# A change to a kernel

A Trainium2 kernel in raw Bass. Each change is traced through the code before it is run; then its result is given, and at the end why.

## The inputs

From the reference program:

~~~python
D_MODEL = 1024
BATCH = 1
SEQ = 256
DEPTH = 2
DEC_BATCH = 8
DEC_SEQ = 8
PAST_LEN = 1024
PAGE_SIZE = 128
D_MIX = D_MODEL
D_A = D_MIX // 2
H_A = 4
DV_A = D_A // H_A
DQK_A = DV_A // 2
D_B = D_MIX - D_A
H_B = 4
DK_B = D_B // H_B
DV_B = D_B // H_B
CONV_W = 4
CHUNK = 64
Q_BLOCK = 128
D_FF = 2816
N_EXPERTS = 8
TOP_K = 2
D_FF_E = 2816
ALPHA = (2 * DEPTH) ** 0.25
BETA_INIT = (8 * DEPTH) ** -0.25
LN_EPS = 1e-5
N_DENSE = (DEPTH + 1) // 2
N_MOE = DEPTH // 2
A_Q = 2 * H_A * DQK_A
A_K = 2 * H_A * DQK_A
A_V = H_A * DV_A
B_QKV = 3 * D_B
B_BETA = H_B
B_DECAY = H_B
B_GATE = D_B
D_IN = A_Q + A_K + A_V + B_QKV + B_BETA + B_DECAY + B_GATE
SPLIT_IDX = (A_Q, A_Q + A_K, A_Q + A_K + A_V, A_Q + A_K + A_V + B_QKV,
             A_Q + A_K + A_V + B_QKV + B_BETA, A_Q + A_K + A_V + B_QKV + B_BETA + B_DECAY)
kernel_name = 'hymba_diffattn_gdn_deepnorm_adaln_step'
~~~

The reference program's inputs, by name, type and shape:

~~~text
x_prompt: float32 [1, 256, 1024]
x_sample: float32 [8, 8, 1024]
cache_k: float32 [2, 80, 128, 4, 128]
cache_v: float32 [2, 80, 128, 4, 128]
state_conv: float32 [2, 8, 3, 1536]
state_delta: float32 [2, 8, 4, 128, 128]
page_table: int32 [8, 8]
c_prompt: float32 [1, 1024]
c_sample: float32 [8, 1024]
w_in: float32 [2, 1024, 3592]
w_out: float32 [2, 1024, 1024]
lam_params: float32 [2, 4, 64]
subln_a: float32 [2, 128]
conv_w: float32 [2, 4, 1536]
a_log: float32 [2, 4]
dt_bias: float32 [2, 4]
norm_b: float32 [2, 128]
ada_w: float32 [2, 1024, 6144]
ada_b: float32 [2, 6144]
ln1_g: float32 [2, 1024]
ln1_b: float32 [2, 1024]
ln2_g: float32 [2, 1024]
ln2_b: float32 [2, 1024]
dense_w_up: float32 [1, 1024, 5632]
dense_w_down: float32 [1, 2816, 1024]
moe_router: float32 [1, 1024, 8]
moe_router_b: float32 [1, 8]
moe_w_up: float32 [1, 8, 1024, 5632]
moe_w_down: float32 [1, 8, 2816, 1024]
~~~

## The kernel

This version passes the check below. Parts that the changes do not touch are left out, as marked.

~~~python
from contextlib import ExitStack
import math
import numpy as np
import concourse.bass as bass
from concourse import mybir
ALU = mybir.AluOpType
ACT = mybir.ActivationFunctionType
AX = mybir.AxisListType
F32 = mybir.dt.float32
I32 = mybir.dt.int32
P = 128
D = 1024
KT = D // P
SEQ = 256
NSEQ = 8
DSEQ = 8
NS = NSEQ * DSEQ
NTOK = SEQ + NS
DEPTH = 2
H = 4
DQK = 64
PAST = 1024
PAGE = 128
NPG = PAST // PAGE
NPOOL = 80
FF = 2816
FT = FF // P
NE = 8
CW = 4
D_IN = 3592
PB = 3 + SEQ + NSEQ * (3 + DSEQ) + 1
ALPHA = (2 * DEPTH) ** 0.25
LN_EPS = 1e-5
NEG = -1e30
LAM_INIT = [0.8 - 0.6 * math.exp(-0.3 * l) for l in range(DEPTH)]
SLOPE = [2.0 ** (-8.0 * (h + 1) / H) for h in range(H)]
LEVELS = [1, 2, 4, 8, 16, 32, 64]
TILES = [(0, 128), (128, 128), (256, 64)]
RING = 6
CH = 256
ADA_W = 2 * D
ADA_LATE = 2 * KT
WIN_COLS = [0, 256, 512, 768] + [1536 + 256 * j for j in range(6)] + [3080, 3336]
N_WIN = len(WIN_COLS)
N_VO = [6 + ADA_LATE + KT, 6 + ADA_LATE]
UP = FF // CH
DN_ROWS = [(0, 8), (8, 8), (16, 6)]
MLP_CH = 2 * UP + 4 * len(DN_ROWS)
MLP_POS = 36
POS_WIN = [KT, KT + N_WIN + N_VO[0] + MLP_POS]
POS_VO = [p + N_WIN for p in POS_WIN]
POS_MLP = [p + n for p, n in zip(POS_VO, N_VO)]
POS_ADA = [p + 2 for p in POS_VO]
POS_WO = [p + ADA_LATE for p in POS_ADA]
POS_NEXT = POS_WO[0] + 4
C_ID, C_TRI, C_TRIS, C_SAME, C_LEV = 0, 128, 256, 320, 384
C_SEQM = C_LEV + 7 * 128
C_LOW = C_SEQM + 8
C_ROW = C_LOW + 64
C_IOTA = C_ROW + 3
C_GRP = C_IOTA + NTOK
C_PAIR = C_GRP + 9
C_KQ = C_PAIR + 64
C_QV = C_KQ + 64
C_LIM = C_QV + 17
C_ADD = C_LIM + 9
NC = C_ADD + 9
# ... lines 68 to 76 stand in the diff
BGROUPS = [(512 * c, 512) for c in range(5)] + [(2560, 256)]
STAGES = [(0, 5, 6), (1, 4, 7), (2, 3)]
N_ST = len(STAGES)
ST_POS = [0, 108, 216]
XN = 512
BLOCKS = XN // P
LAYOUTS = [[((0, 224), (224, 32), (256, 32)), ((0, 320), (320, 32), (352, 32)),
            ((0, 224), (320, 128), (224, 96)), ((0, 320), (320, 96), (416, 96))],
           [((0, 200), (256, 64), (224, 32)), ((0, 320), (320, 64), (384, 32)), ((0, 224), (320, 128), (224, 96))],
           [((0, 96), (96, 96)), ((0, 128), (128, 128)), ((0, 224), (224, 160))]]
PARTS = [[(64, 2, 0, 0), (32, 4, 64, 64)], [(64, 2, 128, 0), (32, 4, 96, 64)]]
TALL = [[(0, 128, 0), (128, 96, 2)], [(0, 32, 0), (32, 128, 2)]]
SIDE = 36
def up_turn(x, j):
    return 6 * (j // 2) + j % 2 if x == 0 else 6 * (j // 4) + 2 + j % 4
def down_turn(x, d):
    return 72 + up_turn(x, d)
def columns(segments):
    return max(c0 + n for c0, n in segments)
def blocks_of(segments):
    return -(-columns(segments) // P)
def groups_of(n):
    return P // n if n in (32, 64) else 1
def row_pieces(c0, n):
    reach = {0: 128, 32: 32, 64: 64, 96: 32}
    out, at = [], 0
    while at < n:
        d = (c0 + at) % P
        m = min(reach[d], reach[at % P], n - at)
        out.append(((c0 + at) // P, d, at, m))
        at += m
    return out
def constant_tables():
    c = np.zeros((P, NC), np.float32)
    j, i = np.arange(P)[:, None], np.arange(P)[None, :]
    c[:, C_ID:C_ID + P] = j == i
    c[:, C_TRI:C_TRI + P] = j <= i
    js, is_ = j[:NS], i[:, :NS]
    c[:NS, C_TRIS:C_TRIS + NS] = (js <= is_) & (js // DSEQ == is_ // DSEQ)
    c[:NS, C_SAME:C_SAME + NS] = js // DSEQ == is_ // DSEQ
    for n, s in enumerate(LEVELS):
        c[:, C_LEV + n * P:C_LEV + (n + 1) * P] = (i // (2 * s) == j // (2 * s)) & (i % (2 * s) >= s) & (j % (2 * s) < s)
    c[:NS, C_SEQM:C_SEQM + 8] = np.arange(NS)[:, None] // DSEQ == np.arange(8)[None, :]
    e, f = np.arange(8)[:, None], np.arange(8)[None, :]
    c[:, C_LOW:C_LOW + 64] = (f < e).astype(np.float32).reshape(1, 64)
    row = np.arange(P)
    rh, ra, rm, rt = row // 32, (row // 16) % 2, (row // 8) % 2, row % 8
    c[:, C_ROW] = [SLOPE[h] for h in rh]
    c[:, C_ROW + 1] = rm == 0
    c[:, C_ROW + 2] = rm == 1
    c[:, C_GRP:C_GRP + 9] = (row % 32)[:, None] == np.arange(9)[None, :]
    for a in range(2):
        c[:, C_PAIR + 32 * a:C_PAIR + 32 * (a + 1)] = (ra == a)[:, None] & ((8 * rh + rt)[:, None] == np.arange(32)[None, :])
    c[:, C_KQ:C_KQ + 64] = (row % 32 < 16)[:, None] & ((32 * ((row // 8) % 2) + 8 * rh + rt)[:, None] == np.arange(64)[None, :])
    c[:, C_IOTA:C_IOTA + NTOK] = np.arange(1, NTOK + 1)[None, :]
    limits = [(0, 224, 1), (5, 32, 2), (5, 32, 0), (1, 200, 1), (4, 64, 2), (7, 32, 2), (2, 96, 1), (2, 128, 1), (2, 128, 0)]
    c[:, C_QV:C_QV + 17] = list(range(8)) + [r for r, _, _ in limits]
    c[:, C_LIM:C_LIM + 9] = [n for _, n, _ in limits]
    c[:, C_ADD:C_ADD + 9] = [w for _, _, w in limits]
    dp = np.full((P, 2, SEQ), NEG, np.float32)
    for qt in range(2):
        q, k = qt * P + np.arange(P)[:, None], np.arange(SEQ)[None, :]
        dp[:, qt] = np.where(q >= k, k - q, NEG)
# ... lines 140 to 160 left out
def trunk_kernel(nc, x_p, x_s, cache_k, cache_v, st_conv, st_delta, ptab, c_p, c_s, w_in, w_out, lam_p,
# ... lines 162 to 164 left out
    with ExitStack() as ctx:
# ... lines 166 to 169 left out
        ps = ctx.enter_context(nc.psum_tensor("ps", [P, 8, 512], F32))
# ... lines 171 to 201 left out
        onesm = sb("onesm", [P, P])
# ... lines 203 to 216 left out
        pt_sb = sb("pt_sb", [1, NSEQ * NPG], I32)
        rowb = mixT[:, :, :].rearrange("p k t -> p (k t)")[0:27, 0:3 * 512]
        ctmp = sb("ctmp", [P, 2, NTOK])
# ... lines 220 to 240 left out
        km0, km1, km2, km3, sG2, oG2, vn2, rr2, rT2 = [cut(512) for _ in range(9)]
        rv = cut(2 * NTOK).rearrange("p (a t) -> p a t", a=2)
# ... lines 243 to 253 left out
        LM1 = ctmp[:, :, :].rearrange("p a t -> p (a t)")[:, 0:512]
# ... lines 255 to 263 left out
        rTs, rrs, vns, oGs = (X0, X0, rT2), (LM0, LT1, rr2), (PP0, PP1, vn2), (XT0, XT1, oG2)
# ... lines 265 to 351 left out
        s_sTd = sem("s_probsT_last")
# ... lines 353 to 358 left out
        s_os = sem("attn_summed")
        s_or = sem("attn_rstd")
# ... lines 361 to 366 left out
        s_unit = sem("prompt_tile_product_taken")
# ... lines 368 to 373 left out
        s_gr = sem("g_r")
# ... lines 375 to 488 left out
        def _(sp):
# ... lines 490 to 516 left out
            for l in range(DEPTH):
# ... lines 518 to 538 left out
                def v_pages(s):
                    numbers = [sp.value_load(pt_sb[0:1, bass.ds(s * NPG + p, 1)], min_val=0, max_val=NPOOL - 1) for p in range(NPG)]
                    for p, pg in enumerate(numbers):
                        if l or not isinstance(s, int) or s:
                            sp.wait_ge(s_vd, 64 * l + s * NPG + p - 7)
# ... lines 544 to 548 left out
                for s in range(NSEQ):
                    sp.wait_ge(s_vd, 64 * l + (NSEQ - 2) * NPG + s + 1)
# ... lines 551 to 603 left out
        def _(pool):
            nc.gpsimd.memset(onesm[:], 1.0).then_inc(s_ones, 1)
# ... lines 606 to 617 left out
            for l in range(DEPTH):
# ... lines 619 to 622 left out
                def pages(s):
                    numbers = [pool.value_load(pt_sb[0:1, bass.ds(s * NPG + p, 1)], min_val=0, max_val=NPOOL - 1) for p in range(NPG)]
                    for p, pg in enumerate(numbers):
                        if not isinstance(s, int) or s > 0 or l > 0:
                            pool.wait_ge(s_kt, 64 * l + s * NPG + p - 7)
# ... lines 628 to 643 left out
                numbers = [pool.value_load(pt_sb[0:1, bass.ds((NSEQ - 1) * NPG + p, 1)], min_val=0, max_val=NPOOL - 1) for p in range(NPG)]
# ... lines 645 to 662 left out
        def _(pe):
# ... lines 664 to 685 left out
            def fill(n, b):
                for _ in range(n):
                    mm(ps[:, b, 0:P], onesm[:], mean1[:], start=True, stop=True)
# ... lines 689 to 927 left out
            def two_experts(segs, i):
# ... lines 929 to 1002 left out
                fill(10, 7)
# ... lines 1004 to 1014 left out
            fill(24, 7)
# ... lines 1016 to 1046 left out
            for l in range(DEPTH):
# ... lines 1048 to 1055 left out
                fill(10, 3)
# ... lines 1057 to 1076 left out
                def l2_sums(b):
# ... lines 1078 to 1082 left out
                    for o in range(2):
                        m = mm(ps[:, 6 + o, 0:NTOK], onesm[:], ctmp[:, o, :], start=True, stop=True)
# ... lines 1085 to 1154 left out
                def score_page(i, n):
                    g = NPAIR * l + i
                    a, p = n // NPG, n % NPG
                    if n == 0:
                        turn_key(i, 0)
                    if n + 1 < 2 * NPG:
# ... lines 1161 to 1177 left out
                def turn_probs(i):
# ... lines 1179 to 1184 left out
                    for p in range(NPG):
                        tr(ps[:, 5 + p // 4, (p % 4) * P:(p % 4 + 1) * P], scb[:, 0, p * P:(p + 1) * P], ident)
                    tr(ps[0:64, 4, P:2 * P], scb[:, 0, PAST:PAST + NS], ident).then_inc(s_sT, 1)
                def value_page(i, n):
                    g = NPAIR * l + i
                    a, p = n // NPG, n % NPG
                    if n == 0:
                        pe.wait_ge(s_sTc, g + 1)
                        pe.wait_ge(s_sTd, g + 1)
# ... lines 1194 to 1203 left out
                    if p == NPG - 1:
# ... lines 1205 to 1214 left out
                def tile_sets():
# ... lines 1216 to 1220 left out
                    def gate_rows(k, T):
# ... lines 1222 to 1224 left out
                        mm(ps[:, 4, 388:392], onesm[:], gcol, start=True, stop=True)
# ... lines 1226 to 1233 left out
                    def keys_by(k, T, f0):
                        begin(k)
                        c0 = P * T
                        for h in range(H):
                            m = mm(unit(h), pB[:, 4 + h, c0:c0 + P], pB[:, f0 + h, c0:c0 + P], start=True, stop=True)
                        m.then_inc(s_uw, 1)
                    def turned(k, src):
                        begin(k)
                        for h in range(H):
                            m = tr(unit(h), src[:, h, :], ident)
                        m.then_inc(s_uw, 1)
                    def product(k, a, b):
                        begin(k)
                        for h in range(H):
                            m = mm(unit(h), a[:, h, :], b[:, h, :], start=True, stop=True)
                        m.then_inc(s_uw, 1)
                    pe.wait_ge(*mods(l, 1))
                    pe.wait_ge(s_bt, l + 1)
                    pe.wait_ge(s_l2d, 4 * (l + 1))
                    for T in range(2):
                        gate_rows(2 * T, T)
                        yield
                        beta_rows(2 * T + 1, T)
                        yield
                    for T in range(2):
                        keys_by(4 + 3 * T, T, 4)
                        yield
                        keys_by(5 + 3 * T, T, 0)
                        yield
                        turned(6 + 3 * T, pB[:, 4:8, P * T:P * (T + 1)])
                        yield
                    X, XT, LM, PP = [[c3(PREP[T][i], P) for T in range(2)] for i in (9, 3, 8, 10)]
                    for T in range(2):
                        pe.wait_ge(s_lm, 17 * l + T + 1)
                        turned(10 + T, LM[T])
                        yield
                    for v in range(1, 7):
                        k = 6 + 6 * v
                        for T in range(2):
                            pe.wait_ge(s_lm, 17 * l + 2 * v + T + 1)
                            product(k + T, LM[T], X[T])
                            yield
                        for T in range(2 if v < 6 else 0):
                            product(k + 2 + T, XT[T], PP[T])
                            yield
                        for T in range(2):
                            product(k + (4 if v < 6 else 2) + T, PP[T], XT[T])
                            yield
                    rr, vn = [[c3(t[T], P) for T in range(2)] for t in (rrs, vns)]
                    QK, kd = [[c3(PREP[T][i], P) for T in range(2)] for i in (2, 5)]
                    LM2_, X2_, XT2_, PP2_ = [c3(PREP[2][i], NS)[0:NS] for i in (8, 9, 3, 10)]
                    def half(h, n=NS):
                        return ps[0:n, 7, h * NS:(h + 1) * NS]
                    def norm_sum(k, T):
                        begin(k)
                        pe.wait_ge(s_goq, 3 * l + T + 1)
                        mm(ps[:, 7, :], onesm[:], sGs[T], start=True, stop=True).then_inc(s_uw, 1)
                    def small_level(k, v):
                        begin(k)
                        pe.wait_ge(s_lm, 17 * l + 15 + v)
                        for h in range(H):
                            m = mm(half(h), LM2_[:, h, :], X2_[:, h, :], start=True, stop=True)
                        m.then_inc(s_uw, 1)
                    pe.wait_ge(s_gRc, 3 * l + 1)
# ... lines 1298 to 1303 stand in the diff
                    mm(ps[0:NS, 6, 388:392], same, gcol, start=True, stop=True)
                    for h in range(H):
                        mm(half(h, P), gcol[:, h:h + 1].to_broadcast([NS, P]), triT, start=True, stop=True)
                    for h in range(H):
                        m = mm(half(H + h, P), small[0:NS, 44 + h:45 + h].to_broadcast([NS, P]), ident[0:NS, 0:NS], start=True, stop=True)
                    m.then_inc(s_uw, 1)
                    yield
                    product(48, XT[0], rr[0])
                    yield
                    begin(49)
                    kS, qS = pB[:, 4:8, SEQ:NTOK], pB[:, 0:4, SEQ:NTOK]
                    for h in range(H):
                        mm(half(h), kS[:, h, :], kS[:, h, :], start=True, stop=True)
                    for h in range(H):
                        m = mm(half(H + h), kS[:, h, :], qS[:, h, :], start=True, stop=True)
                    m.then_inc(s_uw, 1)
                    yield
                    product(50, kd[0], vn[0])
                    yield
                    product(51, vn[0], QK[0])
                    yield
                    product(52, Sp, pB[:, 4:8, P:2 * P])
                    yield
                    begin(53)
                    pe.wait_ge(s_lm, 17 * l + 15)
                    for h in range(H):
                        m = tr(half(h), LM2_[:, h, :], ident[0:NS, 0:NS])
                    m.then_inc(s_uw, 1)
                    yield
                    pe.wait_ge(s_gRc, 3 * l + 2)
                    turned(54, c3(rTs[1], P))
                    yield
                    small_level(55, 1)
                    yield
                    product(56, XT[1], rr[1])
                    yield
                    norm_sum(57, 0)
                    yield
                    begin(58)
                    for h in range(H):
                        mm(half(h), XT2_[:, h, :], PP2_[:, h, :], start=True, stop=True)
                    for h in range(H):
                        m = mm(half(H + h), PP2_[:, h, :], XT2_[:, h, :], start=True, stop=True)
                    m.then_inc(s_uw, 1)
                    yield
                    begin(59)
                    for h in range(H):
                        mm(unit(h), vn[1][:, h, :], QK[1][:, h, :], start=True, stop=False)
                        m = mm(unit(h), Sp[:, h, :], c3(qd1, P)[:, h, :], start=False, stop=True)
                    m.then_inc(s_uw, 1)
                    yield
                    small_level(60, 2)
                    yield
                    product(61, kd[1], vn[1])
                    yield
                    begin(62)
                    for h in range(H):
                        m = mm(half(h), PP2_[:, h, :], XT2_[:, h, :], start=True, stop=True)
                    m.then_inc(s_uw, 1)
                    yield
                    begin(63)
                    for h in range(H):
                        m = tr(ps[0:NS, 7, h * P:(h + 1) * P], kS[:, h, :], ident)
                    m.then_inc(s_uw, 1)
                    yield
                    norm_sum(64, 1)
                    yield
                sets = tile_sets()
                def step():
                    next(sets, None)
                for n in range(2 * NPG):
                    score_page(0, n)
                    if n == 2 * NPG - 1:
                        score_new(0)
                    if n in LEAD_SETS:
                        step()
                for i in range(NPAIR - 1):
                    for j in range(2 * NPG + LEAD + 2):
                        if j >= LEAD + 2:
                            value_page(i, j - LEAD - 2)
                        if j < 2 * NPG:
                            score_page(i + 1, j)
                        if j == 2 * NPG - 1:
                            score_new(i + 1)
                        if j in PAIR_SETS:
                            step()
                        if j == 1 and i:
                            turn_out(i - 1)
                        if j == LEAD - 1:
                            turn_probs(i)
                def state_rows(b):
                    pe.wait_ge(s_kq, l + 1)
                    pe.wait_ge(s_S0[b], 64 * (l + 1))
                    for h in range(H):
                        for s in range(4 * b, 4 * b + 4):
                            g = 32 * (s % 4)
                            m = mm(ps[g:g + 32, 1 + b, h * P:(h + 1) * P],
                                   kqp[:, h, s:s + 2, :].rearrange("p s j -> p (s j)"), Ss[:, s, h, :], start=True, stop=True)
                    m.then_inc(s_kqS, 1)
                turn_out(NPAIR - 2)
                turn_probs(NPAIR - 1)
                for n in range(2 * NPG):
                    value_page(NPAIR - 1, n)
                    if n in LAST_SETS:
                        step()
                    if n == 13:
                        state_rows(0)
                state_rows(1)
                turn_out(NPAIR - 1)
                def attention_sum(g):
# ... lines 1414 to 1420 stand in the diff
                        pe.wait_ge(s_gSc, 32 * l + 8 * (h - 1))
                    for s in range(NSEQ):
                        m = mm(ps[:, 2 + 2 * (h % 2) + s // 4, (s % 4) * P:(s % 4 + 1) * P],
                               kdm[h % 2][s // 4][:, (s % 4) * P:(s % 4 + 1) * P],
# ... lines 1425 to 1431 stand in the diff
                    for b in range(2):
                        m = mm(ps[:, 0, h * P + 64 * b:h * P + 64 * b + 64], Rsb[:, 512 * b + h * P:512 * b + (h + 1) * P],
                               C[:, C_KQ:C_KQ + 64], start=True, stop=True)
# ... lines 1435 to 1463 stand in the diff
                    if c == 1:
                        state_update(2)
                        state_update(3)
                    if c >= 2:
                        pe.wait_ge(s_gSc, 32 * l + 8 * (c + 1))
                    w = take(POS_WO[l] + c)
                    two_tiles(w, WO_BANK[c], mixT).then_inc(s_chunk, 1)
                    if c:
                        ln_mean(4 * l + 1, (2 * c - 2, 2 * c - 1))
                def next_rows(ks):
                    if l == 0:
                        for k in ks:
                            ada_rows(1, 0, k, 6)
                ln(4 * l + 1, 6, lambda: next_rows((0,)))
                next_rows((1, 2, 3))
                if l:
                    fill(10, 3)
                ln(4 * l + 2, 0, lambda: next_rows((4,)))
                next_rows((5, 6, 7))
                if l:
                    fill(10, 3)
                if l == 0:
                    dense()
                else:
                    narrow(wr, 7, 2 * l + 1)
                    narrow_rows(DEPTH, 6).then_inc(s_rt, 1)
                    def token_rows(t):
                        c0, nt = TILES[t]
                        for k in range(KT):
                            m = tr(ps[0:nt, 2 * t + k // 4, (k % 4) * P:(k % 4 + 1) * P], hT[:, k, c0:c0 + nt], ident)
                        m.then_inc(s_hrT, 1)
                    token_rows(0)
                    pe.wait_ge(s_sel, 1)
                    for t, (c0, nt) in enumerate(TILES):
                        for u in range(t + 1):
                            nu = TILES[u][1]
                            mm(ps[0:nt, 7, 8 * t:8 * t + 8], onesm[0:nu, 0:nt] if u < t else tri[0:nt, 0:nt], route[0:nu, 0, u, 0:NE],
                               start=(u == 0), stop=(u == t))
                    for u, (c0, nu) in enumerate(TILES):
                        m = mm(ps[:, 7, 24:32], onesm[0:nu, :], route[0:nu, 0, u, 0:NE], start=(u == 0), stop=(u == 2))
                    m.then_inc(s_pos, 1)
                    token_rows(1)
                    token_rows(2)
                    fill(20, 6)
                    pe.wait_ge(s_hr, 4)
                    pe.wait_ge(s_route, 2)
                    for i in range(N_ST):
                        by_code(pe, i, lambda segs: (three_experts if i < 2 else two_experts)(segs, i))
                ln(4 * l + 3, 6 if l == 0 else 0)
                if l + 1 < DEPTH:
                    fill(10, 3)
            for k in range(KT):
                pe.wait_ge(s_lnin, KT * 8 + k + 1)
                for t, (c0, nt) in enumerate(TILES):
                    m = tr(ps[0:nt, 2 * t + k // 4, (k % 4) * P:(k % 4 + 1) * P], xT[:, k, c0:c0 + nt], ident)
                if k % 4 == 3:
                    m.then_inc(s_yT, 1)
        @block.scalar
        def _(act):
            A = nc.scalar.activation
            link = Chain(act, s_ca)
            def ln_exp_table():
                nc.scalar.preload_act_table_set("natural_log_exp_and_others")
# ... lines 1527 to 1548 left out
            def rinv(out, psum, scale, bias, last):
                act.wait_ge(*last)
                link(A(lnv[:, 0:psum.shape[-1]], psum, ACT.Ln, scale=scale, bias=cols[:, 1:2]))
                return A(out, lnv[:, 0:psum.shape[-1]], ACT.Exp, scale=-0.5, **({"bias": bias} if bias is not None else {}))
# ... lines 1553 to 1555 left out
            A(vecT[:, 0, 0:100], ps[:, 0, 0:100], ACT.Copy).then_inc(s_vec, 1)
            A(vecT[:, 1, 0:96], ps[:, 0, P:P + 96], ACT.Copy).then_inc(s_vec, 1)
            A(vecT[:, 2, 0:64], ps[:, 0, 2 * P:2 * P + 64], ACT.Copy).then_inc(s_vec, 1)
# ... lines 1559 to 1561 left out
            def mod_rows(l, q, bank):
# ... lines 1563 to 1565 left out
                A(mrow, ps[:, bank, :], ACT.Copy).then_inc(s_adE, 1)
            ln_stats(0)
            for l in range(DEPTH):
# ... lines 1569 to 1577 left out
                A(pBs[:, :, :, 0:3], ps[:, 7, 0:288].rearrange("p (f s r) -> p f s r", f=12, r=3), ACT.Copy).then_inc(s_histc, 1)
                def conv_silu(f):
                    act.wait_ge(s_conv, 12 * l + f + 1)
                    A(pB[:, f, 0:NTOK], ctmp[:, f % 2, :], ACT.Silu).then_inc(s_csil, 1)
                for c in range(N_WIN):
                    act.wait_ge(s_chunk, POS_WIN[l] + c + 1)
                    b = 2 * (c % 4)
                    if c < 4:
                        A(pA[:, 2 * c:2 * c + 2, :], ps[:, b:b + 2, 0:NTOK], ACT.Copy,
                          scale=DQK ** -0.5 if c < 2 else 1.0).then_inc(s_pev, 1)
                    elif c < 10:
                        f = 2 * (c - 4)
                        A(pB[:, f:f + 2, 3:3 + SEQ], ps[:, b:b + 2, 0:SEQ], ACT.Copy)
                        link(A(pBs[:, f:f + 2, :, 3:11], ps[:, b:b + 2, SEQ:NTOK].rearrange("p a (s r) -> p a s r", r=8), ACT.Copy))
                        A(tail[:, f:f + 2, 0:3], pB[:, f:f + 2, SEQ:SEQ + 3], ACT.Copy)
                        A(tail[:, f:f + 2, 3:27].rearrange("p f (s r) -> p f s r", r=3), pBs[:, f:f + 2, :, 8:11], ACT.Copy
# ... lines 1594 to 1602 left out
                for b in range(5):
                    if b < 4:
                        if b >= 1:
                            act.wait_ge(s_l2s, 4 * l + b)
                        A(ctmp[:], pB[:, 2 * b:2 * b + 2, 0:NTOK], ACT.Square).then_inc(s_l2q, 1)
# ... lines 1608 to 1619 left out
                for u in range(8):
# ... lines 1621 to 1637 left out
                    A(ptr[:, u % 2, 0:nk], ps[:, 4, 0:nk], ACT.Copy).then_inc(s_pTc, 1)
                    act.wait_ge(s_pV, 8 * l + u + 1)
                    A(oA[:, h, qt * P:(qt + 1) * P], ps[:, 5, 0:P], ACT.Copy).then_inc(s_pO, 1)
                act.wait_ge(s_ones, 10 + l + 1)
                def pair_q(i):
                    if l or not (isinstance(i, int) and i == 0):
                        act.wait_ge(s_sS, NPAIR * l + i)
                    for a in range(2):
                        for m_ in range(2):
                            r = slice(64 * m_, 64 * m_ + 64)
                            m = A(qbd[r, a, :, 16 * a + 8 * m_:16 * a + 8 * m_ + 8],
                                  pA[r, 0:H, bass.ds(SEQ + a * DSEQ + i * (2 * DSEQ), DSEQ)], ACT.Copy)
                    m.then_inc(s_qb, 1)
                def pair_k(i, ns):
                    g = NPAIR * l + i
                    for n in ns:
# ... lines 1654 to 1656 left out
                        A(ktb[:, n % 2, :], ps[:, n % 2, :], ACT.Copy).then_inc(s_ktA, 1)
# ... lines 1658 to 1660 left out
                def probs_out(i):
# ... lines 1662 to 1665 left out
                    A(ptb[:, 0:4, :], ps[:, 5, :].rearrange("p (a n) -> p a n", a=4), ACT.Copy).then_inc(s_sTc, 1)
                def rows_out(i, a):
# ... lines 1668 to 1670 left out
                    A(ob[:, a, :], ps[:, 4 + a, 256 - 256 * a:384 - 256 * a], ACT.Copy, scale=small[:, 111:112]).then_inc(s_ob, 1)
                def turned_out(i):
                    act.wait_ge(s_oT, NPAIR * l + i + 1)
                    A(oA[:, :, bass.ds(SEQ + i * (2 * DSEQ), 2 * DSEQ)].rearrange("p h (a t) -> p h a t", a=2),
                      ps[:, 6, 0:64].rearrange("p (a h t) -> p h a t", a=2, h=H), ACT.Copy).then_inc(s_sO, 1)
                def tile_sets():
# ... lines 1677 to 1680 left out
                    def copied(k, dst):
                        act.wait_ge(s_uw, N_SETS * l + k + 1)
                        A(dst, ps[:, 7, :], ACT.Copy).then_inc(s_unit, 1)
# ... lines 1684 to 1687 left out
                    def decayed_keys(k, T):
# ... lines 1689 to 1691 left out
                        for h in range(H):
                            m = A(c3(PREP[T][5], P)[:, h, :], ps[:, 7, h * P:(h + 1) * P], ACT.Copy, scale=small[:, b + 8 + h:b + 9 + h])
                        m.then_inc(s_unit, 1)
                    def small_copied(k):
                        act.wait_ge(s_uw, N_SETS * l + k + 1)
                        A(c3(PP2, NS)[0:NS], ps[0:NS, 7, 0:256].rearrange("p (h t) -> p h t", h=H), ACT.Copy).then_inc(s_unit, 1)
# ... lines 1698 to 1706 left out
                        decays(T)
                        yield
                    for T in range(2):
                        yield
                        yield
                        decayed_keys(6 + 3 * T, T)
                        yield
                    yield
                    yield
                    for v in range(1, 7):
                        for T in range(2):
                            copied(6 + 6 * v + T, PREP[T][10])
                            yield
                        for _ in range(4 if v < 6 else 2):
                            yield
                    copied(46, rrs[0])
                    yield
                    b = T_SUMS[2]
                    act.wait_ge(s_uw, N_SETS * l + 48)
                    act.wait_ge(s_gGc, 3 * l + 3)
                    A(Gb2, ps[:, 7, 0:256].rearrange("p (h t) -> p h t", h=H), ACT.Exp).then_inc(s_unit, 1)
                    A(QK2[0:NS], QK2[0:NS], ACT.Exp)
                    A(small[0:NS, b + 8:b + 12], small[0:NS, b + 8:b + 12], ACT.Exp).then_inc(s_gE, 1)
                    yield
                    copied(48, vns[0])
                    yield
                    yield
                    yield
                    copied(51, oGs[0])
                    act.wait_ge(s_unit, N_SETS * l + 52)
                    A(sGs[0], oGs[0], ACT.Square).then_inc(s_goq, 1)
                    yield
                    yield
                    yield
                    copied(54, rrs[1])
                    yield
                    small_copied(55)
                    yield
                    copied(56, vns[1])
                    yield
                    out_rstd(57, 0)
                    yield
                    yield
                    copied(59, oGs[1])
                    act.wait_ge(s_unit, N_SETS * l + 60)
                    A(sGs[1], oGs[1], ACT.Square).then_inc(s_goq, 1)
                    yield
                    small_copied(60)
                    yield
                    yield
                    yield
                    act.wait_ge(s_gE, 3 * l + 3)
                    act.wait_ge(s_uw, N_SETS * l + 64)
                    for h in range(H):
                        m = A(kd2[0:NS, h, :], ps[0:NS, 7, h * P:(h + 1) * P], ACT.Copy, scale=small[0:NS, b + 8 + h:b + 9 + h])
                    m.then_inc(s_unit, 1)
                    yield
                    out_rstd(64, 1)
                    yield
                sets = tile_sets()
                def step():
                    next(sets, None)
                pair_q(0)
# ... lines 1770 to 1776 stand in the diff
                    pair_k(i + 1, (0,))
                    for j in range(2 * NPG + LEAD + 2):
                        pair_k(i + 1, range(j + 1, min(j + 2, 2 * NPG)))
                        if j == 1 and i == 0:
                            pair_exp(0)
                        if j == LEAD + 1 + NPG:
                            rows_out(i, 0)
                        if j in PAIR_SETS:
                            step()
                        if j == 1 and i:
                            turned_out(i - 1)
                        if j == LEAD - 1:
                            probs_out(i)
                        if j == 2 * NPG + 1:
                            pair_exp(i + 1)
                    rows_out(i, 1)
                turned_out(NPAIR - 2)
                probs_out(NPAIR - 1)
                for n in range(2 * NPG):
                    if n == NPG - 1:
                        rows_out(NPAIR - 1, 0)
                    if n in LAST_SETS:
                        step()
                act.wait_ge(s_kqS, 2 * l + 1)
                A(Rsb[:, 0:512], ps[:, 1, :], ACT.Copy).then_inc(s_kqc, 1)
                rows_out(NPAIR - 1, 1)
                turned_out(NPAIR - 1)
                act.wait_ge(s_sO, NPAIR * (l + 1))
                act.wait_ge(s_unit, N_SETS * (l + 1))
                def square_out(h):
                    if h >= 2:
                        act.wait_ge(s_os, H * l + h - 1)
                    A(ctmp[:, h % 2, :], oA[:, h, :], ACT.Square).then_inc(s_oq, 1)
                def rinv_out(g):
# ... lines 1811 to 1822 stand in the diff
                square_out(0)
                square_out(1)
                rinv_out(0)
                square_out(2)
                rinv_out(1)
                right_rows()
                square_out(3)
                value_rows()
                rinv_out(2)
                act.wait_ge(s_goa, l + 1)
                A(sG2[:, 0:256].rearrange("p (h t) -> p h t", h=H), c3(oG2, NS), ACT.Square).then_inc(s_goq, 1)
                rinv_out(3)
                act.wait_ge(s_gos, l + 1)
                link(A(sG2[:, 0:256], ps[:, 7, 0:256], ACT.Ln, scale=1.0 / P, bias=cols[:, 1:2]))
                A(sG2[:, 0:256], sG2[:, 0:256], ACT.Exp, scale=-0.5).then_inc(s_gor, 1)
                ln_post(4 * l + 1, l, 0)
                ln_mod(4 * l + 2, l, 1)
                def silu(pos, e, n0, n, first):
                    for j in range(UP):
                        act.wait_ge(s_chunk, pos + 2 * j + 1 + e * MLP_POS)
                        if j >= 2 or not first:
                            act.wait_ge(s_ff, n0 + j - 1)
                        A(sil[:, j % 2, :, 0:n], ps[:, 4 * (j % 2):4 * (j % 2) + 2, 0:n], ACT.Silu).then_inc(s_sil, 1)
                def pack(segs, i):
                    N = columns(segs)
                    for k in range(KT):
                        act.wait_ge(s_xeT, KT * i + k + 1)
                        A(XEs[i][:, k, 0:N], ps[:, k, 0:N], ACT.Copy).then_inc(s_xe, 1)
                def silu_big(segs, c, i):
                    n = segs[0][1]
                    nt = BGROUPS[c][1] // P
                    act.wait_ge(s_bf, 6 * i + c)
                    act.wait_ge(*moe_done(i, up_turn(0, 4 * c + 1)))
                    if n <= 256:
                        m = A(silB[:, 0:nt, 0:n], ps[:, 0:nt // 2, :].rearrange("p b (u n) -> p (b u) n", u=2)[:, :, 0:n], ACT.Silu)
                    else:
                        for h in range(2):
                            m = A(silB[:, 0:nt, n // 2 * h:n // 2 * (h + 1)],
                                  ps[:, 2 * h:2 * h + nt // 2, :].rearrange("p b (u n) -> p (b u) n", u=2)[:, :, 0:n // 2], ACT.Silu)
                    m.then_inc(s_bs, 1)
                def silu_columns(dst, bank, G, c):
                    if G == 4 and c == 2:
                        A(dst[:, 0:P], ps[:, bank, 0:P], ACT.Silu)
                        return A(dst[0:64, P:2 * P], ps[0:64, bank, P:2 * P], ACT.Silu)
                    n = GROUPS[c][1] // G
                    return A(dst[:, 0:n], ps[:, bank, 0:n], ACT.Silu)
                def turned_columns(dst, bank, M, G, c):
                    if G == 4 and c == 2:
                        A(dst[:, 16:20, :], ps[:, bank, 0:P].rearrange("p (g t) -> p g t", g=4), ACT.Copy)
                        return A(dst[:, 20:22, :], ps[:, bank, P:P + 64].rearrange("p (g t) -> p g t", g=2), ACT.Copy)
                    J = GROUPS[c][1] // (G * P)
                    return A(dst[:, 8 * c:8 * c + G * J, :].rearrange("p (g j) t -> p j g t", g=G),
                             ps[:, bank, 0:J * P].rearrange("p (j g t) -> p j g t", j=J, g=G), ACT.Copy)
                def silu_small(segs, g, i):
                    M = segs[1 + g // 3][1]
                    G, c = groups_of(M), g % 3
                    act.wait_ge(s_sf, 6 * i + g)
                    act.wait_ge(*moe_done(i, up_turn(1, 8 * g + 3)))
                    if G == 1:
                        nt = GROUPS[c][1] // P
                        m = A(stores[g // 3][:, 8 * c:8 * c + nt, 0:M],
                              ps[:, 4:6, :].rearrange("p b (u n) -> p (b u) n", u=4)[:, 0:nt, 0:M], ACT.Silu)
                    else:
                        m = silu_columns(silS, 4, G, c)
# ... lines 1887 to 1895 left out
                def gate_rows(segs, banks, i):
                    per = 12 // blocks_of(segs)
                    for r in range(blocks_of(segs)):
                        act.wait_ge(s_gtT, 12 * i + per * (r + 1))
                        A(GT[:, r, :], ps[:, banks[r % 2], 0:NTOK], ACT.Copy).then_inc(s_gt, per)
                def three_experts(segs, i):
# ... lines 1902 to 1909 left out
                    if segs[0][1] <= 256:
                        gate_rows(segs, (4, 5), i)
                        act.wait_ge(*last)
                        A(yT[:, 0:4, 0:segs[0][1]], ps[:, 0:2, :].rearrange("p b (u n) -> p (b u) n", u=2)[:, :, 0:segs[0][1]], ACT.Copy).then_inc(s_fr, 1)
                        act.wait_ge(s_tr, i + 1)
                        A(frow[:, 0, :].rearrange("p (b n) -> p b n", b=2), ps[:, 0:2, :], ACT.Copy).then_inc(s_fr, 1)
                    else:
                        act.wait_ge(*last)
                        A(frow[:, 0, :].rearrange("p (b n) -> p b n", b=2), ps[:, 0:2, :], ACT.Copy).then_inc(s_fr, 2)
                        gate_rows(segs, (4, 5), i)
                def two_experts(segs, i):
                    pack(segs, i)
                    for x in range(2):
# ... lines 1923 to 1943 left out
                        if n == 96:
                            M, G, t0, _ = PARTS[x][0]
                            for g in range(G):
                                m = A(frow[t0 % P:t0 % P + M, t0 // P, 512 * g:512 * (g + 1)], ps[M * g:M * (g + 1), 4, :], ACT.Copy)
                        elif n == P:
                            m = A(frow[:, x, 0:512], ps[:, 4, :], ACT.Copy)
                        else:
                            r0, nr, b = TALL[x][0]
                            t0 = segs[x][0] + r0
                            m = A(frow[t0 % P:t0 % P + nr, t0 // P, :].rearrange("p (b n) -> p b n", b=2), ps[0:nr, b:b + 2, :], ACT.Copy)
# ... lines 1954 to 1965 left out
                else:
                    act.wait_ge(s_out, 16 * 8 * DEPTH)
                    for t, (c0, nt) in enumerate(TILES):
                        act.wait_ge(s_hrT, t + 1)
                        A(hrow[0:nt, t, :].rearrange("p (a n) -> p a n", a=2), ps[0:nt, 2 * t:2 * t + 2, :], ACT.Copy).then_inc(s_hr, 1)
# ... lines 1971 to 1978 left out
            A(yout[:, 0, 512:], ps[:, 1, :], ACT.Copy).then_inc(s_y, 1)
            A(yout[0:NS, 2, 512:], ps[0:NS, 5, :], ACT.Copy).then_inc(s_y, 1)
        @block.vector
        def _(dve):
# ... lines 1983 to 2016 left out
            def residual(src, k0, l, half, last=True):
# ... lines 2018 to 2023 left out
                t = seqs(ctmp[:, :, 0:NS])
# ... lines 2025 to 2027 left out
                m = V.tensor_tensor(xT[:, k0:k0 + 2, SEQ:], xT[:, k0:k0 + 2, SEQ:], ctmp[:, :, 0:NS], ALU.add)
# ... lines 2029 to 2045 left out
            for l in range(DEPTH):
                if l == 0:
                    for d in range(DEPTH):
                        for a in range(2):
                            link(V.tensor_tensor(ctmp[:, 0, 0:64], lamb[:, d, 128 * a:128 * a + 64], lamb[:, d, 128 * a + 64:128 * a + 128], ALU.mult))
                            m = V.tensor_reduce(lamw[:, d, a:a + 1], ctmp[:, 0, 0:64], AX.X, ALU.add)
# ... lines 2052 to 2068 left out
                for f in range(12):
# ... lines 2070 to 2073 left out
                    out_s = ctmp[:, f % 2, SEQ:].rearrange("p (s r) -> p s r", r=DSEQ)
                    out_p = ctmp[:, f % 2, 0:SEQ]
# ... lines 2076 to 2185 left out
                def pair_probs(i):
# ... lines 2187 to 2191 left out
                    V.tensor_copy(ptb[:, 4:8, :], ps[:, 6, :].rearrange("p (a n) -> p a n", a=4)).then_inc(s_sTd, 1)
# ... lines 2193 to 2346 left out
                for n in range(2 * NPG):
                    if n in LEAD_SETS:
# ... lines 2349 to 2352 left out
                for i in range(NPAIR - 1):
                    for j in PAIR_SETS:
# ... lines 2355 to 2357 left out
                        if j == LEAD - 1:
# ... lines 2359 to 2361 left out
                        if j == 2 * NPG - 1:
# ... lines 2363 to 2365 left out
                for _ in LAST_SETS:
                    step()
                def mix_out(h):
                    dve.wait_ge(s_or, H * l + h + 1)
                    V.scalar_tensor_tensor(out=mixT[:, h, :], in0=oA[:, h, :], scalar=lamw[:, l, 5:6], in1=rv[:, h % 2, :],
# ... lines 2371 to 2555 left out
                else:
# ... lines 2557 to 2567 left out
                    pw3 = ctmp[:, 0, 0:192].rearrange("p (t i j) -> p t i j", t=3, i=8)
                    pw4 = ctmp[:, 1, 0:192].rearrange("p (t i j) -> p t i j", t=3, i=8)
# ... lines 2570 to 2584 left out
                    pw = ctmp[:, 0, 0:64].rearrange("p (i j) -> p i j", i=8)
                    pw2 = ctmp[:, 1, 0:64].rearrange("p (i j) -> p i j", i=8)
                    pick = ctmp[:, 1, 64:64 + 17 * 8].rearrange("p (i j) -> p i j", j=8)
                    worth = ctmp[:, 0, 64:64 + 17 * 8].rearrange("p (i j) -> p i j", j=8)
# ... lines 2589 to 2650 left out
~~~

## The check

Each version is built for the chip and then run in the instruction-level simulator with its race detector on. The run must end, and the outputs must be finite and agree with the reference within bounds. A version can fail by a data race, a semaphore race, a deadlock, NaN or inf, wrong values, a read of memory that it has not written, or a refusal by the build. The simulator fills memory that was never written with NaN and refuses most reads of bytes that still belong to an earlier tile.

## Change 1, to the kernel above

~~~diff
--- before.py
+++ after.py
@@ -68,9 +68,10 @@
 NPAIR = NSEQ // 2
 LEAD = 4
 N_SETS = 65
-LEAD_SETS = [n for n in range(2 * NPG) if n not in (1, 3)]
-PAIR_SETS = [j for j in range(2 * NPG + LEAD + 2) if j % 2 or j >= 2 * NPG]
-LAST_SETS = [0, 1, 3, 4, 6, 7, 9, 10, 12]
+LEAD_SETS = [0, 2, 4, 6, 7, 8, 9, 10, 11, 12, 13, 14, 15]
+LEAD_COPIES = [1, 2, 5, 6, 7, 8, 9, 10, 11, 12, 13, 14, 15]
+PAIR_SETS = [1, 3, 5, 6, 7, 8, 9, 10, 11, 12, 13, 14, 15, 17, 19, 21]
+LAST_SETS = [1, 3, 5, 7]
 WO_BANK = [0, 6, 2, 4]
 T_SUMS = [64, 76, 112]
 GROUPS = [(0, 1024), (1024, 1024), (2048, 768)]
@@ -1298,6 +1299,7 @@
                     turned(46, c3(rTs[0], P))
                     yield
                     begin(47)
+                    pe.wait_ge(s_sTd, NPAIR * l + NPAIR - 1)
                     gcol = small[0:NS, 32:36]
                     triT, same = C[0:NS, C_TRIS:C_TRIS + NS], C[0:NS, C_SAME:C_SAME + NS]
                     mm(ps[0:NS, 6, 384:388], triT, gcol, start=True, stop=True)
@@ -1414,7 +1416,7 @@
                     pe.wait_ge(s_oq, H * l + g + 1)
                     if g >= 2:
                         pe.wait_ge(s_or, H * l + g - 1)
-                    mm(ps[:, 3 + g % 2, 0:NTOK], onesm[:], ctmp[:, g % 2, :], start=True, stop=True).then_inc(s_os, 1)
+                    mm(ps[:, 6 - g % 2, 0:NTOK], onesm[:], ctmp[:, g % 2, :], start=True, stop=True).then_inc(s_os, 1)
                 def state_update(h):
                     pe.wait_ge(s_gkm, H * l + h + 1)
                     if h >= 2:
@@ -1425,7 +1427,7 @@
                                c3(vn2, P)[:, h, :], start=True, stop=True)
                     m.then_inc(s_gS, 1)
                 pe.wait_ge(s_sO, NPAIR * (l + 1))
-                fill(3, 6)
+                fill(4, 3)
                 attention_sum(0)
                 pe.wait_ge(s_kqc, 2 * (l + 1))
                 for h in range(H):
@@ -1435,29 +1437,29 @@
                 m.then_inc(s_gR, 1)
                 attention_sum(1)
                 attention_sum(2)
-                fill(3, 6)
+                fill(4, 3)
                 pe.wait_ge(s_unit, N_SETS * (l + 1))
                 pe.wait_ge(s_gRc, 3 * l + 3)
                 for h in range(H):
                     m = tr(ps[0:NS, 7, h * P:(h + 1) * P], c3(rT2, NS)[:, h, :], ident)
                 m.then_inc(s_gRt, 1)
-                fill(4, 6)
+                fill(4, 3)
                 pe.wait_ge(s_gr, l + 1)
                 for h in range(H):
                     m = mm(ps[0:NS, 7, h * P:(h + 1) * P], XT2[0:NS, h, :], c3(rr2, P)[0:NS, h, :], start=True, stop=True)
                 m.then_inc(s_gRt, 1)
                 attention_sum(3)
-                fill(3, 6)
+                fill(4, 3)
                 pe.wait_ge(s_gv, l + 1)
                 for h in range(H):
                     m = mm(ps[:, 0, h * P:h * P + NS], c3(vn2, P)[0:NS, h, :], QK2[0:NS, h, :], start=True, stop=True)
                 m.then_inc(s_gO, 1)
-                pe.wait_ge(s_or, H * (l + 1))
                 state_update(0)
                 pe.wait_ge(s_goq, 3 * l + 3)
                 mm(ps[:, 7, 0:256], onesm[:], sG2[:, 0:256], start=True, stop=True).then_inc(s_gos, 1)
+                pe.wait_ge(s_or, H * (l + 1))
                 state_update(1)
-                fill(3, 6)
+                fill(4, 1)
                 pe.wait_ge(s_mB, 3 * (l + 1))
                 pe.wait_ge(s_mA, H * (l + 1))
                 for c in range(4):
@@ -1770,7 +1772,7 @@
                 pair_k(0, (0,))
                 for n in range(2 * NPG):
                     pair_k(0, range(n + 1, min(n + 2, 2 * NPG)))
-                    if n in LEAD_SETS:
+                    if n in LEAD_COPIES:
                         step()
                 for i in range(NPAIR - 1):
                     pair_q(i + 1)
@@ -1811,12 +1813,12 @@
                     act.wait_ge(s_os, H * l + g + 1)
                     if g >= 2:
                         act.wait_ge(s_mA, H * l + g - 1)
-                    rinv(rv[:, g % 2, :], ps[:, 3 + g % 2, 0:NTOK], 1.0 / P, None, (s_or, H * l + g)).then_inc(s_or, 1)
+                    rinv(rv[:, g % 2, :], ps[:, 6 - g % 2, 0:NTOK], 1.0 / P, None, (s_or, H * l + g)).then_inc(s_or, 1)
                 def right_rows():
                     act.wait_ge(s_gRt, 2 * l + 1)
+                    A(rr2[0:NS, :], ps[0:NS, 7, :], ACT.Copy).then_inc(s_gr, 1)
                     A(c3(qd2, NS).rearrange("p h (b n) -> p h b n", b=2),
                       ps[:, 0, :].rearrange("p (h b q n) -> p h b q n", h=H, b=2, q=2)[:, :, :, 1, :], ACT.Copy)
-                    A(rr2[0:NS, :], ps[0:NS, 7, :], ACT.Copy).then_inc(s_gr, 1)
                 def value_rows():
                     act.wait_ge(s_gRt, 2 * l + 2)
                     A(vn2[0:NS, :], ps[0:NS, 7, :], ACT.Copy).then_inc(s_gv, 1)
~~~

### Trace

**Step 1. The hunks.**
- Schedule lists: `LEAD_SETS`, `PAIR_SETS` and `LAST_SETS` change, and `LEAD_COPIES` is new. They place 65 sets, which mostly use PSUM bank 7 with s_uw and s_unit.
- Set 47: an added PE wait on s_sTd, before writes to banks 6 and 7.
- `attention_sum`: bank `3 + g % 2` becomes `6 - g % 2`.
- Fills: bank 6 becomes bank 3, the last becomes bank 1; counts become 4.
- The wait on s_or for H*(l+1) moves from before `state_update(0)` to before `state_update(1)`.
- ACT lead loop uses `LEAD_COPIES`.
- `rinv_out` reads `6 - g % 2`; `right_rows` copies rr2 (with s_gr) before qd2.

**Step 2. Do the lists still place 65 sets?** LEAD has 13 entries. PAIR has 1, 3, then 5 to 15 (11 entries), then 17, 19, 21, so 16; three pairs give 48. LAST has 4. The sum is 13+48+4 = 65 = N_SETS. `LEAD_COPIES` also has 13, so ACT stays in step with PE. Lead covers sets 0–12, pair 0 covers 13–28, pair 1 covers 29–44, pair 2 covers 45–60, LAST covers 61–64. The DVE loop tests `if j == LEAD - 1` (3) and `if j == 2 * NPG - 1` (15) inside `for j in PAIR_SETS`; both values are in the list, so neither call is lost.

**Step 3. Can ACT and PE block each other in the lead?** PE runs sets 0, 1, 2, 3 at n = 0, 2, 4, 6; ACT takes them at n = 1, 2, 5, 6. At n=1 ACT first copies key 2, which PE turns in `score_page(0, 1)`, after set 0 and before set 1. ACT then takes set 0, and PE meets set 1 only at n=2. Set 2 leaves PE at n=4; ACT copies key 6 at n=5, turned in `score_page(0, 5)`, then takes set 2; PE needs that only at n=6, where its score uses key 6, already copied before the step. From n=6 both lists agree up to set 12 at n=15. No cycle appears in the printed order; the hidden waits of `score_page` are unchanged.

**Step 4. The pair loop.** Middle trip, i=1: sets 31 to 41 run at j = 5 to 15. ACT calls `rows_out(1, 0)` at j=13 before its step; PE issues `value_page(1, 7)` at j=13 before its step, so what ACT awaits is already queued. At j=3 PE steps before `turn_probs`, and ACT steps before `probs_out`. `pair_exp(i + 1)` follows ACT's step at j=17, while the DVE branch for scores sits at j=15 and PE's `score_new` precedes its own j=15 step. These orders are consistent. The bodies of the DVE branches are left out.

**Step 5. Set 47 and bank 6.** Set 47 has index 2 in pair 2, so j=5. Earlier lists gave index 5, j=11, after `value_page(2, 0)` had waited on s_sTd. Now `value_page` starts at j=6, so that wait comes too late, while `turn_probs(2)` at j=3 has filled banks 5 and 6 and DVE reads `ps[:, 6, :]`. Does a PE write to bank 6 collide with that read? The added line waits for 4l+3. Each pair increments s_sTd once, on the copy that reads bank 6, so 4l+3 means the copy for pair index 2 is complete. The collision is closed.

Can that wait hang? DVE reaches `pair_probs(2)` at j=3, before set 47 at j=5, and PE has issued `turn_probs(2)` at j=3. Set 46 sits at PE j=3 and waits on s_gRc 3l+1; its DVE increment is in left-out lines. DVE's own step for set 46 is also at j=3, before the left-out branch if the step stands in lines 2355–2357, so no cycle is shown.

ACT's `turned_out(1)` also reads bank 6, at j=1. It precedes ACT's copy of set 46, whose s_unit `begin(47)` presumably awaits (its body is left out); ACT is strict FIFO, as the Trainium skill's PSUM page states. The next bank 6 write, `turn_out(2)`, follows sets 48 to 60. ACT's set 47 waits s_gGc 3l+3, presumably DVE's take of these columns, before its s_unit increment.

**Step 6. The LAST part.** Sets 61–64 run at n = 1, 3, 5, 7. At n=7 ACT calls `rows_out(3, 0)` first; PE's `value_page(3, 7)` precedes set 64, so the order holds. `state_rows(0)` stays at n=13. DVE may now run its part of set 64 while value pages 8–15 are still running; with set 64 at n=12 it could already run beside pages 13–15. Its buffer aliases are in left-out lines.

**Step 7. Banks of the attention sums.** g = 0, 1, 2, 3 use banks 6, 5, 6, 5; `rinv_out` reads the same expression. Bank 6 was last read by `turned_out(3)`, bank 5 by `rows_out(3, 1)`. PE waits `s_sO` for NPAIR*(l+1) before the first sum, and `rows_out(3, 1)` precedes `turned_out(3)` on ACT. Sum 2 waits s_or H*l+1, sum 3 waits H*l+2, so each bank's Ln is finished before it is rewritten. N is 320 fp32 columns, within a bank.

**Step 8. Fills.** Bank 3 held attention sum 1 straight after the same s_sO wait before the change, so it is free of readers there. No printed ACT or DVE access touches bank 3 until `state_update(0)` fills banks 2 and 3. Of the changed fills only `fill(4, 1)` follows after that, in bank 1. ACT's Rsb copy of bank 1 was closed by `s_kqc` for 2*(l+1), and WO chunk 0 writes banks 0 and 1 later on the same engine. DVE reading banks 2 and 3 therefore meets none of the changed fills.

**Step 9. The moved s_or wait.** `state_update(0)` now runs before rinv 3. It touches banks 2 and 3 (h=0), not 5 or 6; bank 2's state rows are covered by s_kqc. `state_update(1)` writes banks 4 and 5, and bank 5 is read by rinv 3: the wait stands directly before it. WO chunk 1 (banks 6 and 7) comes later still.

Does a cycle arise? PE's sum into bank 7 needs s_goq 3l+3, which ACT issues after s_goa and before `rinv_out(3)`. Neither `rinv_out(3)` nor s_goa needs more of PE than sum 3 and the gO product, both issued. ACT's s_gos wait comes after `rinv_out(3)`, and PE's matmul for it no longer waits on s_or. Even if DVE's s_gkm increment follows all the `mix_out` calls, rinv 3 can proceed.

**Step 10. `right_rows`.** Releasing s_gr early lets PE write bank 7 while ACT reads bank 0 for qd2: different banks. Bank 0 is rewritten by the gO product after s_gv, which `value_rows` raises later on ACT, so the qd2 read is complete. A consumer of qd2 behind s_gO is ordered by s_gv too. A DVE consumer relying on s_gr alone would lose its order; those lines are left out, and the only printed wait on s_gr is PE's, for rr2. rr2 itself is copied before the increment.

**Step 11. Weighing.** No certain fault was found. The riskiest new access is set 47's write into bank 6, closed by `pe.wait_ge(s_sTd, NPAIR * l + NPAIR - 1)`; next is `state_update(1)` into bank 5, closed by the relocated s_or wait. What remains is the unseen consumer of qd2 and the unseen s_gRc increment. The forecast is a pass, with a race or a hang as the small remainder.

Verdict before the run: it passes the check (chance of passing: 84 in 100).

### Result

The version passed the check. It also gave the right result on a Trainium2 chip.

## Why change 1 passed

A near version failed with a data race:

~~~text
PsumBankConflict: PSUM bank conflict (core 0): PE WRITE(ps) and the earlier DVE READ(ps) both use PSUM bank 6, partitions 0-31, and nothing orders them: the earlier instruction is DVE instruction #318 and engine PE is only synchronized with DVE instructions through #314.
Prior Instruction I-26431 : DVE TensorCopy out=[dt.float32@region_set+9856:[[12544, 128], [1, 512]]] in=[dt.float32@ps_set+3072:[[4096, 128], [1, 512]]]  update:S[s_probsT_last]++1
[cut]
~~~

From that version to this one:

~~~diff
--- before.py
+++ after.py
@@ -1300,4 +1300,5 @@
                     yield
                     begin(47)
+                    pe.wait_ge(s_sTd, NPAIR * l + NPAIR - 1)
                     gcol = small[0:NS, 32:36]
                     triT, same = C[0:NS, C_TRIS:C_TRIS + NS], C[0:NS, C_SAME:C_SAME + NS]
~~~

The place most likely to break is set 47. The new `PAIR_SETS` puts sets 45 to 60 in the third pair, so set 47 falls at j = 5. The old list had it at j = 11, behind the `pe.wait_ge(s_sTd, g + 1)` of `value_page(2, 0)`, which PE issues at j = 6. That earlier position protected it.

At j = 3 `turn_probs(2)` fills banks 5 and 6, and DVE copies `ps[:, 6, :]` into `ptb[:, 4:8, :]`. Set 47 then writes `ps[0:NS, 6, 384:388]`. The rule comes from the message and from the Trainium skill's PSUM page: two engines may not use one bank and quadrant with nothing ordering them, even at disjoint addresses.

The near version differs only by lacking `pe.wait_ge(s_sTd, NPAIR * l + NPAIR - 1)`. Its message names a DVE TensorCopy from `ps_set+3072`, which is 6 × 512 and so bank 6, raising `s_probsT_last`, and an unordered PE write. The message prints no PE instruction, but the one differing line stands just before set 47's writes, and `value_page(2, 0)` at j = 6 already waits for the same count, so the write it orders is set 47's.

With NPAIR = 4 the added wait asks for 4l + 3, the third copy of the layer. The passing version also ran correctly on a chip; the near version's chip behaviour is not run.

The trace in hindsight. The forecast was right. Step 5 decided it: it placed set 47 at j = 5, found the lost wait and closed it with 4l + 3.

Step 8 has one false clause: "Bank 3 held attention sum 1". By `3 + g % 2` bank 3 held sums 0 and 2, and sum 1 was in bank 4. Its conclusion stands, because sum 0 came behind the same s_sO wait.

Step 5's `begin(47)` and s_gGc readings, step 6's aliases, step 9's s_goa and step 10's qd2 consumer rested on left-out lines. The result shows no race or hang there in the simulator, and the one chip result was right.

To carry over. When a schedule list moves a set earlier, recount its new position and check which waits it used to follow, by PSUM bank and quadrant rather than by address.
